# Spacing of the per-tile gate and embedding events (t2, pg, pe and their DVE takes) in the plan of the decoder step

A Trainium2 kernel in raw Bass, reviewed for correctness before it was run.

## The reference

~~~python
import math
import jax, jax.numpy as jnp
from jax import lax
import numpy as np
D_MODEL = 1024
BATCH = 1
SEQ = 512
DEPTH = 1
DEC_BATCH = 8
DEC_SEQ = 1
PAST_LEN = 4096
PAGE_SIZE = 128
PLE_DIM = 256
A_WIDTH = D_MODEL
A_GROUPS = 8
A_GROUP_DIM = A_WIDTH // A_GROUPS
A_CHUNK = 128
GLA_HEADS = 4
GLA_DK = D_MODEL // 2 // GLA_HEADS
GLA_DV = D_MODEL // GLA_HEADS
GLA_RANK = 16
GLA_TAU = 16.0
GLA_CHUNK = 16
PEER_HEADS = 8
PEER_NKEYS = 128
PEER_N = PEER_NKEYS * PEER_NKEYS
PEER_DKEY = 256
PEER_TOPK = 16
PEER_BLOCK = 128
DEEPNORM_ALPHA = (2.0 * DEPTH) ** 0.25
DEEPNORM_BETA = (8.0 * DEPTH) ** -0.25
LN_EPS = 1e-5
IN_SIZES = (A_WIDTH, A_WIDTH, GLA_HEADS * GLA_DK, GLA_HEADS * GLA_DK, GLA_HEADS * GLA_DV, GLA_HEADS * GLA_DV, GLA_RANK, D_MODEL, D_MODEL)
IN_COLS = sum(IN_SIZES)
kernel_name = 'hybrid_gmlp_gla_peer_decoder_step'
def _layernorm(x, g, b):
    xf = x.astype(jnp.float32)
    mu = jnp.mean(xf, axis=-1, keepdims=True)
    var = jnp.mean(jnp.square(xf - mu), axis=-1, keepdims=True)
    return ((xf - mu) * lax.rsqrt(var + LN_EPS) * g + b).astype(x.dtype)
def _chunk_spatial_gate(u, v, w_s, b_s):
    bsz, L, _ = v.shape
    c = min(L, A_CHUNK)
    n = L // c
    mask = jnp.tril(jnp.ones((c, c), dtype=bool))
    w = jnp.where(mask, w_s[:, :c, :c], 0)
    vc = v.reshape(bsz, n, c, A_GROUPS, A_GROUP_DIM)
    z = jnp.einsum('gts,bnsgd->bntgd', w, vc) + b_s[:, :c].T[:, :, None]
    return u * z.reshape(bsz, L, A_WIDTH)
def _gla_chunk(S, qkvg):
    q, k, v, g = qkvg
    c = q.shape[1]
    b = jnp.cumsum(g, axis=1)
    o_inter = jnp.einsum('bthk,bhkv->bthv', q * jnp.exp(b), S)
    mask = jnp.tril(jnp.ones((c, c), dtype=bool))[None, :, :, None, None]
    diff = b[:, :, None] - b[:, None, :]
    decay = jnp.where(mask, jnp.exp(jnp.minimum(diff, 0.0)), 0.0)
    att = jnp.einsum('bthk,bshk,btshk->bhts', q, k, decay)
    o = o_inter + jnp.einsum('bhts,bshv->bthv', att, v)
    b_last = b[:, -1]
    S_new = jnp.exp(b_last)[..., None] * S + jnp.einsum('bshk,bshv->bhkv', k * jnp.exp(b_last[:, None] - b), v)
    return S_new, o
def _gla(q, k, v, g, S0):
    bsz, L = q.shape[:2]
    c = math.gcd(L, GLA_CHUNK)
    n = L // c
    def to_chunks(t):
        return jnp.moveaxis(t.reshape(bsz, n, c, *t.shape[2:]), 1, 0)
    S_fin, o = lax.scan(_gla_chunk, S0, (to_chunks(q), to_chunks(k), to_chunks(v), to_chunks(g)))
    o = jnp.moveaxis(o, 0, 1).reshape(bsz, L, GLA_HEADS, GLA_DV)
    return o, S_fin
def _peer(x, w_q, keys, u_tab, v_tab):
    bsz, L, d = x.shape
    T = bsz * L
    blk = math.gcd(T, PEER_BLOCK)
    half = PEER_DKEY // 2
    keys_f = keys.astype(jnp.float32)
    def block(xb):
        q = (xb @ w_q).reshape(blk, PEER_HEADS, 2, half).astype(jnp.float32)
        mu = jnp.mean(q, axis=-1, keepdims=True)
        q = (q - mu) * lax.rsqrt(jnp.mean(jnp.square(q - mu), axis=-1, keepdims=True) + LN_EPS)
        s = jnp.einsum('thpd,hpnd->thpn', q, keys_f)
        s1, i1 = lax.top_k(s[:, :, 0], PEER_TOPK)
        s2, i2 = lax.top_k(s[:, :, 1], PEER_TOPK)
        cand = (s1[..., :, None] + s2[..., None, :]).reshape(blk, PEER_HEADS, PEER_TOPK * PEER_TOPK)
        sc, ci = lax.top_k(cand, PEER_TOPK)
        e1 = jnp.take_along_axis(i1, ci // PEER_TOPK, axis=-1)
        e2 = jnp.take_along_axis(i2, ci % PEER_TOPK, axis=-1)
        idx = e1 * PEER_NKEYS + e2
        gate = jax.nn.softmax(sc, axis=-1)
        h = jax.nn.gelu(jnp.einsum('thkd,td->thk', u_tab[idx], xb).astype(jnp.float32))
        w = (gate * h).astype(xb.dtype)
        return jnp.einsum('thk,thkd->td', w, v_tab[idx])
    y = lax.map(block, x.reshape(T // blk, blk, d))
    return y.reshape(bsz, L, d)
def _layer(x, p, S0, w_in, w_s, b_s, ln_v_g, ln_v_b, w_gk, b_gk, gla_norm_g, w_br_a, w_br_b, w_o,
           ln1_g, ln1_b, peer_wq, peer_keys, peer_u, peer_v, ln2_g, ln2_b, w_pe, w_pg):
    bsz, L, _ = x.shape
    proj = x @ w_in
    splits = np.cumsum(IN_SIZES)[:-1].tolist()
    ua, va, q, k, v, r, gk_low, g_a, g_b = jnp.split(proj, splits, axis=-1)
    va_n = _layernorm(jax.nn.gelu(va), ln_v_g, ln_v_b)
    y_a = _chunk_spatial_gate(jax.nn.gelu(ua), va_n, w_s, b_s)
    qf = q.reshape(bsz, L, GLA_HEADS, GLA_DK).astype(jnp.float32) * (GLA_DK ** -0.5)
    kf = k.reshape(bsz, L, GLA_HEADS, GLA_DK).astype(jnp.float32)
    vf = v.reshape(bsz, L, GLA_HEADS, GLA_DV).astype(jnp.float32)
    log_a = jax.nn.log_sigmoid((gk_low @ w_gk + b_gk).astype(jnp.float32)).reshape(bsz, L, GLA_HEADS, GLA_DK) / GLA_TAU
    o, S_new = _gla(qf, kf, vf, log_a, S0.astype(jnp.float32))
    o = o * lax.rsqrt(jnp.mean(jnp.square(o), axis=-1, keepdims=True) + LN_EPS) * gla_norm_g.astype(jnp.float32)
    y_b = jax.nn.silu(r) * o.reshape(bsz, L, GLA_HEADS * GLA_DV).astype(x.dtype)
    m = jax.nn.sigmoid(g_a) * (y_a @ w_br_a) + jax.nn.sigmoid(g_b) * (y_b @ w_br_b)
    x1 = _layernorm(DEEPNORM_ALPHA * x + m @ w_o, ln1_g, ln1_b)
    x2 = _layernorm(DEEPNORM_ALPHA * x1 + _peer(x1, peer_wq, peer_keys, peer_u, peer_v), ln2_g, ln2_b)
    x3 = x2 + (p @ w_pe) * jax.nn.sigmoid(x2 @ w_pg)
    c = min(L, A_CHUNK)
    return x3, S_new, va_n[:, L - c:]
def setup_inputs(seed: int = 0) -> dict:
    key = jax.random.key(seed)
    ks = jax.random.split(key, 32)
    def nrm(k, shape, scale):
        return jax.random.normal(k, shape, jnp.float32) * scale
    return {
        'x_prompt': nrm(ks[0], (BATCH, SEQ, D_MODEL), 1.0),
        'x_sample': nrm(ks[1], (DEC_BATCH, DEC_SEQ, D_MODEL), 1.0),
        'state_gla': nrm(ks[2], (DEPTH, DEC_BATCH, GLA_HEADS, GLA_DK, GLA_DV), 0.5),
        'p_prompt': nrm(ks[3], (DEPTH, BATCH, SEQ, PLE_DIM), 1.0),
        'p_sample': nrm(ks[4], (DEPTH, DEC_BATCH, DEC_SEQ, PLE_DIM), 1.0),
        'w_in': nrm(ks[5], (DEPTH, D_MODEL, IN_COLS), D_MODEL ** -0.5),
        'w_s': nrm(ks[6], (DEPTH, A_GROUPS, A_CHUNK, A_CHUNK), A_CHUNK ** -0.5),
        'b_s': 1.0 + nrm(ks[7], (DEPTH, A_GROUPS, A_CHUNK), 0.1),
        'ln_v_g': 1.0 + nrm(ks[8], (DEPTH, A_WIDTH), 0.05),
        'ln_v_b': nrm(ks[9], (DEPTH, A_WIDTH), 0.02),
        'w_gk': nrm(ks[10], (DEPTH, GLA_RANK, GLA_HEADS * GLA_DK), GLA_RANK ** -0.5),
        'b_gk': nrm(ks[11], (DEPTH, GLA_HEADS * GLA_DK), 0.1),
        'gla_norm_g': 1.0 + nrm(ks[12], (DEPTH, GLA_DV), 0.05),
        'w_br_a': nrm(ks[13], (DEPTH, A_WIDTH, D_MODEL), A_WIDTH ** -0.5),
        'w_br_b': nrm(ks[14], (DEPTH, GLA_HEADS * GLA_DV, D_MODEL), (GLA_HEADS * GLA_DV) ** -0.5),
        'w_o': nrm(ks[15], (DEPTH, D_MODEL, D_MODEL), DEEPNORM_BETA * D_MODEL ** -0.5),
        'ln1_g': 1.0 + nrm(ks[16], (DEPTH, D_MODEL), 0.05),
        'ln1_b': nrm(ks[17], (DEPTH, D_MODEL), 0.02),
        'peer_wq': nrm(ks[18], (DEPTH, D_MODEL, PEER_HEADS * PEER_DKEY), D_MODEL ** -0.5),
        'peer_keys': nrm(ks[19], (DEPTH, PEER_HEADS, 2, PEER_NKEYS, PEER_DKEY // 2), (PEER_DKEY // 2) ** -0.5),
        'peer_u': nrm(ks[20], (DEPTH, PEER_N, D_MODEL), D_MODEL ** -0.5),
        'peer_v': nrm(ks[21], (DEPTH, PEER_N, D_MODEL), DEEPNORM_BETA),
        'ln2_g': 1.0 + nrm(ks[22], (DEPTH, D_MODEL), 0.05),
        'ln2_b': nrm(ks[23], (DEPTH, D_MODEL), 0.02),
        'w_pe': nrm(ks[24], (DEPTH, PLE_DIM, D_MODEL), PLE_DIM ** -0.5),
        'w_pg': nrm(ks[25], (DEPTH, D_MODEL, D_MODEL), D_MODEL ** -0.5),
    }
def reference(x_prompt, x_sample, state_gla, p_prompt, p_sample, w_in, w_s, b_s, ln_v_g, ln_v_b, w_gk, b_gk,
              gla_norm_g, w_br_a, w_br_b, w_o, ln1_g, ln1_b, peer_wq, peer_keys, peer_u, peer_v, ln2_g, ln2_b,
              w_pe, w_pg):
    yp, ys = x_prompt, x_sample
    gla_p, gla_s, cv_p, cv_s = [], [], [], []
    for i in range(DEPTH):
        params = (w_in[i], w_s[i], b_s[i], ln_v_g[i], ln_v_b[i], w_gk[i], b_gk[i], gla_norm_g[i], w_br_a[i],
                  w_br_b[i], w_o[i], ln1_g[i], ln1_b[i], peer_wq[i], peer_keys[i], peer_u[i], peer_v[i],
                  ln2_g[i], ln2_b[i], w_pe[i], w_pg[i])
        s0_prompt = jnp.zeros((x_prompt.shape[0], GLA_HEADS, GLA_DK, GLA_DV), jnp.float32)
        yp, sp, vp = _layer(yp, p_prompt[i], s0_prompt, *params)
        ys, ss, vs = _layer(ys, p_sample[i], state_gla[i], *params)
        gla_p.append(sp)
        gla_s.append(ss)
        cv_p.append(vp)
        cv_s.append(vs)
    return (yp, ys, jnp.stack(gla_p), jnp.stack(gla_s), jnp.stack(cv_p), jnp.stack(cv_s))
_drawn_inputs = setup_inputs
def setup_inputs(seed=0):
    import zlib
    import numpy as np
    out = dict(_drawn_inputs(seed))
    spreads = {}
    factors = {'ln_v_b': 2.857, 'ln2_b': 3.224}
    for name, (base, spread) in spreads.items():
        noise = np.random.default_rng([zlib.crc32(name.encode()), seed]).standard_normal(out[name].shape)
        drawn = base * np.exp(spread * noise) if base else spread * noise
        out[name] = __import__('jax').numpy.asarray(drawn.astype(out[name].dtype))
    for name, factor in factors.items():
        out[name] = (out[name] * factor).astype(out[name].dtype)
    return out
~~~

## The kernel before

This version passed the check below.

Parts that the change does not touch are left out, as marked.

~~~python
import math
from contextlib import ExitStack
import concourse.bass as bass
from concourse import mybir
F32 = mybir.dt.float32
U32 = mybir.dt.uint32
ALU = mybir.AluOpType
ACT = mybir.ActivationFunctionType
AX = mybir.AxisListType
D = 1024
T, S = 512, 8
N = T + S
NT = T // 128
KC = D // 128
G = 8
H, DK, DV, RANK = 4, 128, 256, 16
PH, NK, TOPK = 8, 128, 16
SLOTS = PH * TOPK
EPS = 1e-5
ALPHA = 2.0 ** 0.25
TAU = 16.0
NEG = -3.0e38
BC = 256
BLOCKS = [f"{name}{i}" for name, width in (("q", H * DK), ("k", H * DK), ("v", D), ("va", D), ("ua", D), ("r", D),
                                           ("ga", D), ("gb", D), ("bra", D), ("brb", D)) for i in range(width // BC)]
TILES = ((0, 1), (2, 3, NT))
NG = (256, 256 + S)
CW = 256 + S
RING = 4
ROUTE_PARTS = 7
AHEAD = 4
ITERS = NT * PH
UB, VB = 6, 8
LAG = 4
LATE, END = 15, ITERS - 1
FIRST_SUMS = {(1, 3): 0, (1, 6): 4, (1, 10): 8, (1, 15): 12}
FIRST_V = {(0, k + 2): k for k in range(VB)} | {(1, k + 1): k for k in range(VB, 12)} | {(1, k + 2): k for k in (12, 13)} | {
    (2, k - 14): k for k in (14, 15)}
X2_OF_FIRST = 2 * PH
PAIR = 2 * TOPK
SAMPLE_ROUTES_AT = 19
SAMPLE_DOTS_AT, SAMPLE_SUMS_AT = 26, 28
REST_AT = {0: 18, 1: 20, 2: 27, NT: 30}
def group(j):
    return 0 if j < 2 else 1
def rows(j):
    return 128 if j < NT else S
def cols(j):
    return slice(128 * j, 128 * j + rows(j))
def local(j):
    return slice(128 * (j % 2), 128 * (j % 2) + 128) if j < NT else slice(256, CW)
def columns(g, name):
    return [("job", g, name, i, c) for i in range(2 if name in ("q", "k") else 4) for c in range(2)]
def natural(g, name, i):
    return [("job", g, name, i, j) for j in TILES[g]]
def weave(a, b):
    out, done = [], 0
    for i, e in enumerate(a):
        out.append(e)
        upto = (i + 1) * len(b) // len(a)
        out += b[done:upto]
        done = upto
    return out
def spread_norm(name):
    return [("job", 1, name, i, c) for i in range(2) for c in range(2)]
def mixers(g):
    j0, j1 = TILES[g][:2]
    q = columns(g, "q")
    low, decay = [("job", g, "low", 0)], [("job", g, "decay", h) for h in range(H)]
    v = [natural(g, "v", i) for i in range(4)]
    if g:
        out = q + columns(g, "k") + low + v[0] + decay + [("soft", g)] + v[1] + [("scan", g)] + v[2] + [("decays", j0)]
        out += v[3] + [("decays", j1), ("decays", NT)]
    else:
        out = low + q[:2] + decay + [("soft", g)] + q[2:] + [("scan", g)] + columns(g, "k")
        out += v[0] + [("decays", j0)] + v[1] + [("decays", j1)] + v[2] + v[3]
    r = columns(g, "r")
    att, o, kv, ot = ({j: [("job", g, name, i, j) for i in range(2)] for j in TILES[g]} for name in ("att", "o", "kv", "ot"))
    out += [att[j0][0], r[0], o[j0][0], kv[j0][0], att[j0][1], r[1], r[2], o[j0][1], kv[j0][1], att[j1][0], r[3], r[4],
            o[j1][0], kv[j1][0], ("rms", j0), att[j1][1], r[5], r[6], o[j1][1], kv[j1][1], r[7], ("rms", j1)]
    gb = columns(g, "gb")
    gb = gb[4:] + gb[:4]
    if g:
        out += ot[j0] + [("job", g, "sk", 0, NT)] + gb[:1] + ot[j1]
        for h in range(H):
            out += [("head", h)] + [("job", g, "outer", h, pair) for pair in range(4)] + [("query", h)]
            out += gb[2 * h + 1:min(2 * h + 2, 7)] + [("job", g, "os", h, NT)] + gb[2 * h + 2:min(2 * h + 3, 7)]
        va = [natural(g, "va", i) for i in range(4)]
        out += [("rms", NT)] + gb[7:] + va[0] + ot[NT] + va[1] + va[2] + va[3]
    else:
        out += ot[j0] + gb[:1] + ot[j1] + gb[1:]
    out += columns(g, "brb")
    if g:
        out += spread_norm("normv")
    if not g:
        for i in range(4):
            out += natural(g, "va", i)
    ua = columns(g, "ua")
    vln = [("vln", j, part) for j in TILES[g] for part in range(2)]
    out += weave(ua, vln)
    out += weave(columns(g, "ga"), [("job", g, "z", half, j) for j in TILES[g] for half in range(2)])
    out += weave(columns(g, "bra"), spread_norm("norm1")) if g else columns(g, "bra")
    return out
def out_rows(g):
    return [("job", g, "wo", i, j) for i in range(4) for j in TILES[g]]
def queries(g):
    return [("job", g, "wq", i, j) for i in range(PH) for j in TILES[g]]
def cost(e):
    if e[0] == "x1":
        return 3.5
    if e[0] == "job":
        return {"low": 1.5, "decay": 1.0, "wo": 3.8, "wq": 3.8, "att": 1.2, "o": 1.6, "kv": 1.0, "ot": 1.0, "z": 2.0,
                "outer": 1.4, "os": 3.2, "sk": 1.0, "t1": 1.0, "t2": 1.0, "normv": 0.9, "norm1": 0.9}.get(e[2], 3.6)
    return 1.0
def spread_over(events, first, last):
    table, total, run = {}, sum(cost(e) for e in events), 0.0
    start = first[0] * TOPK + first[1]
    n = last[0] * TOPK + last[1] - start + 1
    for e in events:
        at = start + min(int(run / total * n), n - 1)
        table.setdefault(divmod(at, TOPK), []).append(e)
        run += cost(e)
    return table
def turn(g, name, j):
    return [("job", g, name, half, j) for half in range(2)]
def rest(j):
    return turn(1, "t2", j) + [("job", 1, w, s, j) for s in range(4) for w in ("pg", "pe")]
def choice(j, h):
    parts = [("route", j, h, part) for part in range(ROUTE_PARTS)]
    return parts[:2] + [("q turn", j, h), ("scores", j, h)] + parts[2:]
DENSE = [(2, 6), (NT, 0), (2, 7), (NT, 1), (3, 0), (3, 1), (3, 2)]
def choices_at():
    table = {}
    def put(events, step, slots):
        for e, k in zip(events, slots):
            table.setdefault(divmod(TOPK * step + k, TOPK), []).append(e)
    for r in range(1, ITERS):
        if divmod(r, PH) in DENSE:
            continue
        if r == 1:
            put(choice(0, 1)[6:], -1, (1, 3, 5))
        elif r == 2:
            put(choice(0, 2), -1, (9, 10, 11, 12, 13, 14, 16, 18, 20))
        elif r == 3:
            put(choice(0, 3), 0, (0, 2, 6, 10, 17, 19, 20, 22, 24))
        elif r == 4:
            put(choice(0, 4), 1, (4, 5, 9, 11, 14, 15, 17, 19, 21))
        elif r == 2 * PH:
            put(choice(*divmod(r, PH)), r - 3, (7, 9, 11, 13, 15, 16, 17, 19, 21))
        else:
            put(choice(*divmod(r, PH)), r - 3, (0, 2, 6, 10, 13, 14, 16, 18, 20))
    for m, at in enumerate(DENSE):
        put(choice(*at), SAMPLE_ROUTES_AT, [11 * m + k for k in (0, 1, 3, 5, 7, 8, 8, 9, 10)])
    put([("samples",)], SAMPLE_ROUTES_AT, (11 * DENSE.index((NT, 1)) + 11,))
    return table
def plan():
    x1 = [[("x1", j, part) for part in range(2)] for j in range(NT + 1)]
    wo = [[("job", 0, "wo", i, j) for i in range(4)] for j in TILES[0]]
    wq = [("job", 0, "wq", i, j) for j in TILES[0] for i in range(PH)]
    first, second = choice(0, 0), choice(0, 1)
    out = mixers(0) + wo[0] + x1[0] + wo[1][:1] + turn(0, "t1", 0) + wq[:1] + first[:2] + wq[1:2] + first[2:4]
    out += second[:2] + first[4:5] + second[2:3] + first[5:] + wo[1][1:2] + second[3:4] + wo[1][2:3] + second[4:5]
    out += wo[1][3:] + wq[2:3] + second[5:6]
    close = out_rows(1) + [e for j in TILES[1] for e in x1[j]]
    close += [e for j in TILES[1] for e in turn(1, "t1", j)]
    wq2 = queries(1)
    behind = spread_over(wq[3:PH] + turn(0, "t1", 1) + wq[PH:] + mixers(1) + close + wq2[:1], (-1, 0), (13, 6))
    behind.update(spread_over(wq2[1:], (13, 10), (15, 15)))
    behind.setdefault((END, 10), []).append(("order", NT - 1))
    for k, e in enumerate(spread_norm("norm2")):
        behind[LATE, 2 + 2 * k] = behind.get((LATE, 2 + 2 * k), []) + [e]
    takes = {}
    for (n, k), events in behind.items():
        for e in events:
            if e[:3] == ("job", 1, "wo"):
                takes.setdefault(divmod(TOPK * n + k + 1, TOPK), []).append(("take", e))
    for at, events in takes.items():
        behind[at] = events + behind.get(at, [])
    for j, at in REST_AT.items():
        behind.setdefault((at, 1), []).append(("order", j))
        for k, e in enumerate(rest(j)):
            behind.setdefault((at, k + 2), []).append(e)
            if e[2] == "pe":
                behind.setdefault((at, k + 4), []).append(("take", e))
    for part, e in enumerate(x1[1]):
        behind[-1, 6 + 2 * part] = [e] + behind.get((-1, 6 + 2 * part), [])
    choices = choices_at()
    for n in range(-1, ITERS + 2):
        for k in range(TOPK if n <= ITERS else LAG):
            if n == SAMPLE_DOTS_AT and k % 2 == 0:
                out.append(("sample dot", k // 2))
            if n == SAMPLE_SUMS_AT and k == 0:
                out.append(("sample weights",))
            if n == SAMPLE_SUMS_AT and k in (6, 7, 14, 15):
                out.append(("job", 1, "ssum", k % 2, k // 8))
            if n == SAMPLE_SUMS_AT + 1 and k in (5, 7):
                out.append(("x2", NT, k // 2 - 2))
            if n + 1 < ITERS:
                out.append(("dots", n + 1, k))
            if PH < n < ITERS and n % PH == 1 and k == LAG:
                out.append(("y", n // PH - 1))
            if 2 * PH < n < ITERS and n % PH == 1 and k in (5, 7):
                out.append(("x2", n // PH - 1, k // 2 - 2))
            if n == X2_OF_FIRST and k in (9, 11):
                out.append(("x2", 0, k // 2 - 4))
            if n in range(ITERS) and k == (0 if n == 1 else 1):
                out.append(("gelu", n))
            if n in range(ITERS) and k == (1 if n == 1 else 3):
                out.append(("weights", n))
                if n % 2:
                    out.append(("spread", n // 2))
            d = FIRST_SUMS.get((n, k), TOPK * (n - 1) + k - 3 - LAG)
            if d % 4 == 0 and d in range(ITERS * TOPK) and (d >= TOPK or (n, k) in FIRST_SUMS):
                out.append(("sums", *divmod(d, TOPK)))
            b = (TOPK * (n - SAMPLE_DOTS_AT) + k + 1) // 2
            if k % 2 and b in range(S):
                out += [("job", 1, "row", b, s) for s in range(2)]
            out += choices.get((n, k), [])
            out += behind.get((n, k), [])
    out += [("embed",)] + [("x2", NT - 1, part) for part in range(2)]
    for half, e in enumerate(turn(1, "t2", NT - 1)):
        out += [e, ("gate start", half)]
    out += [e for i in range(4) for e in (("job", 1, "pg", i, NT - 1), ("gate", i))]
    return out
PLAN = plan()
JOB = {e: n for n, e in enumerate(e for e in PLAN if e[0] == "job")}
ON_DVE = ("kv", "ot", "outer", "brb", "z", "bra", "wo", "pe", "row", "ssum")
ACT_DONE = {e: n + 1 for n, e in enumerate(e for e in JOB if e[2] not in ON_DVE)}
DVE_DONE = {e: n + 1 for n, e in enumerate(e for e in JOB if e[2] in ON_DVE)}
JOB_AT = list(JOB)
BANKS = 3
FIRST = 32 - S
HELD_BLOCKS = [("wo", i, half) for i in range(2) for half in range(2)] + [("wq", 0, 0), ("wq", 0, 1), ("wq", 1, 0), ("wq", 3, 1)]
HELD_FROM = {("job", 0, "va", i, 1): i for i in range(4)}
HELD_FROM.update({("job", 0, "ua", 3, 1): 4, ("job", 0, "ga", 3, 1): 5, ("job", 0, "z", 1, 1): 6, ("job", 0, "bra", 3, 1): 7})
def stream_of(g):
    names = ("q", "k", "v", "r", "gb", "va", "brb", "ua", "ga", "bra") if g else ("q", "k", "v", "r", "gb", "brb", "va", "ua", "ga", "bra")
    order = [(name, 2 if name in ("q", "k") else 4) for name in names]
    out = [(g, name, i) for name, n in order for i in ((2, 3, 0, 1) if name == "gb" else range(n))]
    if g:
        out += [(g, "wo", i, half) for i in range(2) for half in range(2)]
    return out + [(g, "wq", i, half) for i in range(PH // 2) for half in range(2) if g or ("wq", i, half) not in HELD_BLOCKS]
STREAM = stream_of(0) + stream_of(1)
AT = {b: s for s, b in enumerate(STREAM)}
HELD = {b: n for n, b in enumerate(HELD_BLOCKS)}
def last_job(b):
    return max(n for e, n in JOB.items() if e[1:3] == b[:2] and e[3] // (2 if b[1] in ("wo", "wq") else 1) == b[2])
def numbers(keys):
    return {k: n for n, k in enumerate(keys)}
ROUTE = numbers(e[1:3] for e in PLAN if e[0] == "route" and e[3] == 0)
LN = numbers(e[:2] for e in PLAN if e[0] in ("vln", "x1", "x2") and e[2] == 0)
X2 = numbers(e[1] for e in PLAN if e[0] == "x2" and e[2] == 0)
REST = numbers(e[4] for e in PLAN if e[0] == "job" and e[2:4] == ("pg", 3))
PT_IN = {j: 16 * (REST[j] + 1) for j in REST}
U_SAMPLE, V_SAMPLE = (SAMPLE_DOTS_AT + 1) * TOPK, (SAMPLE_SUMS_AT - 1) * TOPK
def u_number(n, k):
    before = k // 2 + 1 if n == SAMPLE_DOTS_AT + 1 else S if n > SAMPLE_DOTS_AT else 0
    return n * TOPK + k + before
def u_sample(b):
    return U_SAMPLE + 3 * b
def v_number(n, k):
    before = 4 * (1 + k // 8) if n == SAMPLE_SUMS_AT - 1 else S if n >= SAMPLE_SUMS_AT else 0
    return n * TOPK + k + before
def v_sample(b):
    return V_SAMPLE + b % 4 + 12 * (b // 4)
def places(first, total, more, until={}):
    free, out, uses, holder = list(range(first)), [], {}, {}
    for m in range(total):
        free = [slot for slot in more.get(m, []) + free if m < until.get(slot, total)]
        slot = free.pop(0)
        out.append((slot, uses.get(slot, 0), holder.get(slot)))
        uses[slot], holder[slot] = uses.get(slot, 0) + 1, m
        free.append(slot)
    return out
U_LATE, V_LATE, V_END = u_number(LATE + 1, 0), v_number(LATE - 1, 0), v_number(END - 1, 4)
EARLY_FROM, EARLY_TO = u_number(1, 3), u_number(5, 0)
EARLY = [UB + 2, UB + 3]
U_PLACE = places(UB, u_number(ITERS - 1, TOPK - 1) + 1, {EARLY_FROM: EARLY, U_LATE: [UB, UB + 1]},
                 {slot: EARLY_TO for slot in EARLY})
U_LAST = sorted((m, slot) for slot, m in {p[0]: m for m, p in enumerate(U_PLACE)}.items() if slot not in EARLY)
V_PLACE = places(VB, v_number(ITERS - 1, TOPK - 1) + 1,
                 {V_LATE: [VB], V_END: [VB + 1 + slot for _, slot in U_LAST]})
def tokens_of(k):
    return 8 * (k % 4) + k // 4
def decoder_step(nc, x_all, x_t, state, p_t, w_blk, w_gkl, w_gk, b_gk, ws_t, ws0, b_s, lnv_g, lnv_b, gn_g,
                 w_o, ln1_g, ln1_b, w_q, keys_t, u_tab, v_tab, ln2_g, ln2_b, w_pe, w_pg,
                 y_all, st_p, st_s, cv_p, cv_s):
    with ExitStack() as ctx:
        def sem(name):
            return ctx.enter_context(nc.semaphore(name))
        def tensor(name, shape, dt=F32):
            return ctx.enter_context(nc.sbuf_tensor(name, shape, dt))
        WORDS = 51944
        base = -(-nc.sbuf_base // 32) * 32
        tensor("arena", [128, WORDS])
        assert nc.sbuf_base == base + 4 * WORDS, (nc.sbuf_base, base)
        placed = []
        def at(off, *shape, dtype=F32):
            n = math.prod(shape)
            assert off + n <= WORDS, (off, n)
            placed.append(off)
            t = nc.alloc_sbuf_tensor_at(f"at{off}_{len(placed)}", [128, *shape], dtype, offset=base + 4 * off)
            return t[(slice(None),) * (1 + len(shape))]
        place = [0]
        def room(n):
            place[0] += n
            return place[0] - n
        def take(*shape):
            return at(room(math.prod(shape)), *shape)
        TW = KC * CW
        O_RING = room(RING * 2048)
        ring = [at(O_RING + 2048 * i, KC, BC) for i in range(RING)]
        ring_wide = [at(O_RING + 2048 * i, KC // 2, 512) for i in range(RING)]
        keysT = take(2 * PH, NK)
        O_X1 = room((NT + 1) * D)
        x1 = at(O_X1, NT + 1, D)
        O_LNA = room(2 * D)
        lna_g, lna_b = at(O_LNA, D), at(O_LNA + D, D)
        ln2g, ln2b = lna_g, lna_b
        O_WS = place[0]
        wsT = take(G, 128)
        Sst = take(H, DV)
        gkl, wgk = take(CW)[0:RANK], take(H * DK)[0:RANK]
        gl = take(KC, RANK)
        bsrow = take(G * 128)[0:1]
        ubuf = [take(D) for _ in range(UB)]
        vbuf = [take(D) for _ in range(VB)]
        O_HELD = place[0] - 4 * 2048
        held_wide = [at(O_HELD + 2048 * i, KC // 2, 512) for i in range(4)]
        assert 4 * 2048 <= VB * D
        O_PAD = place[0]
        wpadV = [take(PAIR, 32) for _ in range(2)]
        Q = [take(PH, 256) for _ in range(2)]
        onehot = take(2, TOPK, TOPK)
        scores = onehot.rearrange("p a b c -> p (a b c)")[:, 0:2 * NK].rearrange("p (a b) -> p a b", a=2)
        cand = onehot.rearrange("p a b c -> p (a b c)")[:, 2 * NK:2 * NK + TOPK * TOPK]
        qT = take(2, 128)
        O_X, O_QK, O_R = room(TW), room(TW), room(TW)
        xT, qkT, rT = (at(o, KC, CW) for o in (O_X, O_QK, O_R))
        gbT, x1T, uaT = qkT, qkT, rT
        held_wide += [at(o, KC // 2, 512) for o in (O_PAD, O_X, O_X1 + 2 * D, O_R)]
        O_L = room(2592)
        logT, gaT = at(O_L, H, CW), at(O_L, KC, CW)
        Ep, Em = at(O_L + H * CW, H, 128), at(O_L + H * CW + 512, H, 128)
        o_at = O_L + H * CW
        oN = [at(o_at, H, DV), at(O_X1 + 2 * D, H, DV)]
        attS, knat = at(o_at + 1024, 2, 128), at(o_at + 1280, 2, 128)
        knatS = at(o_at + 1024, H, 128)[0:S]
        kpad = at(O_L, S, 128)[0:S]
        S0 = [at(O_X1 + 2 * D, S, DV), at(O_LNA, S, DV)]
        mask, ones = take(128), take(128)
        aP = take(128)
        assert place[0] == WORDS, place[0]
        wpg = [at(O_RING, KC, 512), at(O_QK, KC, 512)]
        sg, pT, p_read = at(O_RING + 4096, D), at(O_RING + 5120, 2, 128), at(O_RING + 5376, 2, 128)
        wpe = at(O_X, 2, D)
        x2T = at(O_L, KC, 128)
        idxS, gatesS = at(O_L + 1024, 2, TOPK, dtype=U32), at(O_L + 1056, 2, TOPK)
        idxT, gateT = at(O_L + 1088, PAIR, dtype=U32), at(O_L + 1120, PAIR)
        wpad = at(O_L + 1280, S, S)
        hS, aS = (at(O_L + 1344 + S * i, S) for i in range(2))
        qS = at(O_L + 1392, 2, 256)
        vbuf.append(at(O_WS, D))
        ubuf += [at(O_WS + D + D * i, D) for i in range(2)]
        vbuf += ubuf
        ubuf += [at(O_LNA + D * i, D) for i in range(2)]
        z_bias = Q[1].rearrange("p a b -> p (a b)")[:, 0:G * 128].rearrange("p (a b) -> p a b", a=G)
        hS2 = at(O_L + 1376, 2, S)
        def values(j):
            return x1[:, 2 + j % 2, :] if j < NT else x1[:, NT, :]
        def q_of(j, h):
            return Q[j % 2][:, h, :] if j < NT else qS[:, h, :]
        ident = tensor("ident", [128, 128])
        idx = tensor("idx", [128, AHEAD, TOPK], U32)
        gates = tensor("gates", [128, AHEAD, TOPK])
        wgt, wT = tensor("wgt", [128, 2, PAIR]), tensor("wT", [128, 2, PAIR])
        idxV = [tensor(f"idxV{i}", [128, PAIR], U32) for i in range(4)]
        vals, e12 = (tensor(n, [128, 2, TOPK]) for n in ("vals", "e12"))
        abf = vals
        inds, abu = (tensor(n, [128, 2, TOPK], U32) for n in ("inds", "abu"))
        indf = tensor("indf", [128, 2, TOPK])
        top, ex, iota16 = (tensor(n, [128, TOPK]) for n in ("top", "ex", "iota16"))
        topi = tensor("topi", [128, TOPK], U32)
        iotau = tensor("iotau", [128, TOPK], U32)
# ... lines 385 to 398 left out
        Y = ctx.enter_context(nc.psum_tensor("Y", [128, 2, 512], F32))
        PJ = ctx.enter_context(nc.psum_tensor("PJ", [128, BANKS, 512], F32))
        R = ctx.enter_context(nc.psum_tensor("R", [128, 512], F32))
        XD = ctx.enter_context(nc.psum_tensor("XD", [128, 1024], F32))
# ... lines 403 to 429 left out
        def _(sp):
# ... lines 431 to 470 left out
            for s, b in enumerate(STREAM):
                both.setdefault(last_job(b), []).append(s)
            rest_order = list(REST)
            for e in PLAN:
# ... lines 475 to 558 left out
        def _(pool):
# ... lines 560 to 586 left out
            for n in range(-1, ITERS + 2):
# ... lines 588 to 593 left out
                if n + 1 < ITERS:
                    pool.wait_ge(route_ok, ROUTE[divmod(n + 1, PH)] + 1)
                if n == SAMPLE_DOTS_AT:
                    pool.wait_ge(ids_ok, 2)
# ... lines 598 to 600 left out
                for k in range(TOPK if n <= ITERS else LAG):
# ... lines 602 to 605 left out
                    at_v = FIRST_V.get((n, k), TOPK * (n - 1) + k - LAG)
                    m, i = divmod(at_v, TOPK)
                    if m not in range(ITERS) or m == 0 and (n, k) not in FIRST_V:
                        continue
# ... lines 610 to 799 left out
        def _(v):
# ... lines 801 to 1103 left out
            for e in PLAN:
                what, args = e[0], e[1:]
                if what == "job":
                    if e in DVE_DONE and e[2] not in ("row", "pe") and e[1:3] != (1, "wo"):
                        combine(e)
                    if e[2] == "att":
                        v.wait_ge(pj_done, JOB[e] + 1)
                        v.tensor_tensor(attS, PJ[:, JOB[e] % BANKS, 0:256].rearrange("p (a b) -> p a b", a=2),
                                        mask.unsqueeze(1).broadcast_to([128, 2, 128]), ALU.mult).then_inc(att_ok, 1)
                elif what == "take":
                    combine(args[0])
                elif what == "scan":
# ... lines 1116 to 1399 left out
def kernel(**inputs):
# ... lines 1401 to 1411 left out
    for name in BLOCKS:
# ... lines 1413 to 1417 left out
        else:
            src, c = w_in, starts[kind] + BC * i
        blocks.append(chunked(src[:, c:c + BC], BC)[0])
    x_all = np.concatenate([a["x_prompt"][0], a["x_sample"][:, 0]])
    p_all = np.concatenate([a["p_prompt"][0, 0], a["p_sample"][0, :, 0]])
# ... lines 1423 to 1448 left out
    for name, t in ins.items():
        arrays[f"in_{name}"] = np.ascontiguousarray(t)
        aps.append(nc.dram_tensor(f"in_{name}", t.shape, F32, kind="ExternalInput").ap())
    for name, shape in outs.items():
        aps.append(nc.dram_tensor(f"out_{name}", shape, F32, kind="ExternalOutput").ap())
# ... lines 1454 to 1461 left out
~~~

## The change

The work that closes a finished tile is ten projection jobs: two transposes `t2`, then four `pg` and four `pe` jobs. It used to be packed into consecutive slots of one step of the PEER loop. The change puts these jobs two slots apart for the prompt tiles, so that they run over into the next step and load PE, ACT and DVE more evenly beside the dots and sums. Each `take` of a `pe` job still comes two slots after the job, and the sample tile keeps its dense spacing.

~~~diff
--- before.py
+++ after.py
@@ -177,12 +177,13 @@
     for at, events in takes.items():
         behind[at] = events + behind.get(at, [])
     for j, at in REST_AT.items():
         behind.setdefault((at, 1), []).append(("order", j))
+        step = 1 if j == NT else 2
         for k, e in enumerate(rest(j)):
-            behind.setdefault((at, k + 2), []).append(e)
+            behind.setdefault(divmod(TOPK * at + step * k + 2, TOPK), []).append(e)
             if e[2] == "pe":
-                behind.setdefault((at, k + 4), []).append(("take", e))
+                behind.setdefault(divmod(TOPK * at + step * k + 4, TOPK), []).append(("take", e))
     for part, e in enumerate(x1[1]):
         behind[-1, 6 + 2 * part] = [e] + behind.get((-1, 6 + 2 * part), [])
     choices = choices_at()
     for n in range(-1, ITERS + 2):
~~~

## The check

The check is the build for the chip, then a run in the instruction-level simulator with its race detector on. The run must end, and the outputs must be finite and agree with the reference within bounds. The ways it can end:

A. it passes
B. a data race: two accesses to the same memory (SBUF, PSUM or DRAM) that nothing orders, a PSUM bank conflict among them
C. a semaphore race: a wait that different increments can meet, or an increment or clear that is not ordered with a wait and can change what the wait sees
D. deadlock or hang: instructions wait on each other for ever, whether the build finds the cycle, the simulator stops, or the run times out
E. NaN or inf turns up in an output or on the way
F. wrong values: finite, but they differ from the reference by more than the check allows
G. a read of memory that was never written or still holds another tile's data, or an access out of bounds
H. the build refuses the kernel: no space, an operand or instruction that the hardware rules do not allow, or a check of the builder such as low-precision accumulation
I. the chip stops the program with an error

## The review, before the run

The change only moves events in `PLAN`. SP, ACT, DVE and PE walk that list, and `JOB`, `ACT_DONE` and `DVE_DONE` are derived from it. The question is whether each derived count still matches the order in which an engine really works.

**New positions.** `rest(j)` has indices 0–9, with `pe` at 3, 5, 7 and 9. Jobs go to slot 2k+2 and takes to 2k+4. The last `pe` is at slot 20, which is (at+1, 4), and its take is at slot 22, which is (at+1, 6). Where a take shares a slot with the next `pg`, the take was appended first. That is safe.

**Tiles 0 and 1 (steps 18–19 and 20–21).** The last takes are at (19,6) and (21,6). The other jobs end with step 15, and the rows start at (25,15), so no other job falls between. The dense choices from step 19 are not jobs and leave the PJ numbering alone. Tile 0 finishes before `order` of tile 1 at (20,1), so `x2T`, `sg` and `pT` are reused in the same order as before.

**Values buffers.** The closing jobs of tile 0 use slot 0 of `x1`, not slot 2, which ("y", 2) overwrites at (25,4), well after (19,6). This is safe.

**Rows.** They run from (25,15) to (26,13), and the last sample dot is at (26,14). Tile 2 starts at (27,1). This is safe.

**Sample tile.** `step = 1` keeps step 30 as it was, and x2 of the samples is at (29,5) and (29,7). This is safe.

**Tile 2 (step 27) deserves the least trust.** It now reaches into step 28, where `n == SAMPLE_SUMS_AT and k in (6, 7, 14, 15)` issues the `ssum` jobs. Its last `pe` is at (28,4) and the take is at (28,6). Within one slot the plan appends `ssum` near the top and `out += behind.get((n, k), [])` at the end. The order is therefore:

- (28,4): job pe3, number n
- (28,6): job ssum(0,0), number n+1, then take(pe3)
- (28,7): job ssum(1,0), number n+2
- (28,14): job ssum(0,1), number n+3

`DVE_DONE` numbers DVE jobs in job order, so pe3 gets x+1 and ssum(0,0) gets x+2. The DVE loop combines an `ssum` where its job stands, because only `row`, `pe` and group 1 `wo` are excepted. `pe` waits for `combine(args[0])` under "take". DVE therefore combines ssum(0,0) first, and that increment brings the count to x+1. The take of pe3 only brings x+2. The old schedule had its last take at (27,13), so the two orders agreed.

With `BANKS = 3`, ssum(0,1) uses the bank of pe3. The PE-side wait is left out of the listing, but the tables imply that it waits for `DVE_DONE` of job n, which is x+1. The ssum(0,0) combine satisfies that while DVE has still to read pe3. PE may then write a bank that DVE is about to read. The Trainium skill's PSUM page says that the hardware does not arbitrate such an overlap and that an engine pair must be ordered by bank and quadrant.

**Other edges that might order it.** ssum(1,0) reuses the bank of pg3, an ACT job, and ssum(0,0) that of pe2, taken at (28,2). The sample rows 4–7 are gathered around pool step (28,12). With eight U slots that needs the dot at plan slot (28,4), before the take. The sums at (28,7) and (28,11) use weights spread in step 27. The scores at (28,10) need `qT`; its copy is not shown and would help only if it was itself ordered after the take. No visible line closes the gap.

**Deadlock.** Of the takes, ssum(0,0) needs only that of pe2, so its combine need not wait for the pe3 take and no cycle appears. The total number of increments is unchanged.

**Shapes, dtypes, numerics.** These are unchanged. With lucky timing the values could even be right, but the missing order remains for the race detector. A hidden builder assertion on the order of combines is possible.

Chances: A 10%, B 76%, C 4%, D 2%, E 0.5%, F 4%, G 0.5%, H 2.5%, I 0.5%.

Forecast: B.

## The result

The version failed with a data race.

~~~text
RaceCondition: Single-core race (core 0)
READ(at4096_67_115) without proper synchronization with prior op WRITE(at4096_67_115) which is DVE instruction #2530, but this READ is only synchronized with DVE instructions through #2527.
Prior Instruction I-10258 : DVE TensorTensor wait:S[pj_act]>=231 out=[dt.float32@at4096_67_115_set+768:[[1024, 128], [1, 256]]] in=[dt.float32@at4096_67_115_set+768:[[1024, 128], [1, 256]], dt.float32@PJ_set:[[1536, 128], [1, 256]]] op=AluOpType.mult  update:S[pj_dve]++1
Current Instruction I-10260 : DVE TensorTensor wait:S[pj_dve]>=124 out=[dt.float32@at10240_10_58_set+2816:[[5120, 128], [1, 256]]] in=[dt.float32@at10240_10_58_set+2816:[[5120, 128], [1, 256]], dt.float32@at4096_67_115_set+768:[[1024, 128], [1, 256]]] op=AluOpType.add  update:S[x3_ok]++1
~~~

## The repair

A later version passed the same check. Against the failing version:

~~~diff
--- before.py
+++ after.py
@@ -176,19 +176,19 @@
                 takes.setdefault(divmod(TOPK * n + k + 1, TOPK), []).append(("take", e))
     for at, events in takes.items():
         behind[at] = events + behind.get(at, [])
     for j, at in REST_AT.items():
         behind.setdefault((at, 1), []).append(("order", j))
         step = 1 if j == NT else 2
         for k, e in enumerate(rest(j)):
             behind.setdefault(divmod(TOPK * at + step * k + 2, TOPK), []).append(e)
             if e[2] == "pe":
-                behind.setdefault(divmod(TOPK * at + step * k + 4, TOPK), []).append(("take", e))
+                behind.setdefault(divmod(TOPK * at + step * k + 5 - step, TOPK), []).append(("take", e))
     for part, e in enumerate(x1[1]):
         behind[-1, 6 + 2 * part] = [e] + behind.get((-1, 6 + 2 * part), [])
     choices = choices_at()
     for n in range(-1, ITERS + 2):
         for k in range(TOPK if n <= ITERS else LAG):
             if n == SAMPLE_DOTS_AT and k % 2 == 0:
                 out.append(("sample dot", k // 2))
             if n == SAMPLE_SUMS_AT and k == 0:
                 out.append(("sample weights",))
~~~

## Why

**Cause.** DVE numbers its PJ results in one order and produces them in another. `DVE_DONE = {e: n + 1 for n, e in enumerate(e for e in JOB if e[2] in ON_DVE)}` numbers the jobs by their place in `PLAN`. The DVE loop combines most DVE jobs where they stand, but a `pe` job only at its `take`: `elif what == "take":` then `combine(args[0])`. A count on `pj_dve` therefore means the intended job only while takes keep job order.

**Slots.** For tile 2, `at` is 27 and `step` is 2. The fourth `pe` has index 9 in `rest(j)`, so its job goes to slot 2·9+2 = 20, which is (28, 4). Its take goes to 2·9+4 = 22, which is (28, 6). At (28, 6) the plan also appends `out.append(("job", 1, "ssum", k % 2, k // 8))`, ahead of `out += behind.get((n, k), [])`. Job order is pe3, ssum(0,0). DVE order is ssum(0,0), pe3.

**The numbers.** Counting DVE jobs in plan order:
- Group 0 has 36: kv 4, ot 4, brb 8, z 4, bra 8, wo 8.
- Group 1 has 60: kv 4, ot 6, outer 16, brb 8, z 6, bra 8, wo 12.
- The `pe` jobs of tiles 0 and 1 add 8 and the rows add 16, which makes 120.

The four `pe` jobs of tile 2 are then 121 to 124, and ssum(0,0) is 125. The message has `wait:S[pj_dve]>=124`. The same count over ACT jobs makes pg3 of tile 2 number 231, which is the `wait:S[pj_act]>=231` of the prior instruction. Job pe3 is then number 354 from zero, in bank 0 of three. That fits the `PJ_set` operand without an offset.

**The message.** `at4096` is `sg`, and `+768` is its fourth quarter. The prior instruction multiplies that quarter by the PJ bank. The current one adds it to `x1` at 2816 = 2·1024 + 768, which is `values(2)`. The add waits for 124 in order to follow its own multiply. The combine of ssum(0,0) had already raised `pj_dve` from 123 to 124, so the wait passes on that increment. The multiply, #2530, brings 125, which the add does not wait for. This fits "only synchronized with DVE instructions through #2527".

**Repair.** The only changed line replaces `+ 4` by `+ 5 - step`. With `step` 2 the take lies at 2k+3, so that of pe3 lies at slot 21, (28, 5), before the ssum of (28, 6). DVE order again equals job order, the multiply makes count 124, and the add waits for the right increment. With `step` 1 the offset stays 4, so the sample tile is unchanged. The takes of tiles 0 and 1 also move one slot earlier; no other DVE job fell among them, so that has nothing to do with the fault. The spacing of the jobs is kept.

This cures the collision and does not merely silence the check. The agreement of take order and job order still rests on slot arithmetic, and no assertion on it is printed.

**Not settled.** The body of `combine` is left out, so the wait's link to `DVE_DONE` rests on the matching numbers. That #2527 is the ssum combine is likely, but no line shows it, and #2528 and #2529 are not identified. Whether PE could also have overwritten bank 0 through ssum(0,1) is not shown, since the run stopped at this report.

## On a chip

It can do harm, since the Trainium skill's page "VectorE: DVE Perf Modes" states that the drain between two DVE operations does not make a read after a write on the same engine safe, with stale data measured when no semaphore stood between them. Whether this 256-column multiply and add would go wrong is not shown: the measured cases were a per-partition scalar and the tail of a tile, and one intervening DVE operation removed the effect.

## The review in hindsight

The review was right in the letter and in the cause. The deciding step was "`DVE_DONE` numbers DVE jobs in job order, so pe3 gets x+1 and ssum(0,0) gets x+2", set against the order inside slot (28,6), where the ssum stands ahead of the take. With x = 123 this is the arithmetic of the message.

It placed the damage elsewhere. It expected PE, writing ssum(0,1), to overrun a PSUM bank that DVE still had to read. The tool reported DVE's own add reading `sg` after the multiply of the same take. The body of `combine` is left out above, so the add and its wait could not be read there. Still, the review took the early count to PE alone and did not ask what else on DVE might wait for that job's number.

It left x as a symbol. The job lists in `mixers`, `out_rows`, `rest` and `plan` (group 0 `wo` and the row lines) give 124 for pe3, which would have fixed the value to look for in any wait. Its search for edges that might happen to close the gap did not change the finding.

## What to carry to other kernels

Where a semaphore's target is a job's rank in a plan, check that the engine which increments it finishes the jobs in that rank order; a deferred completion that slides past another job counted on the same semaphore can make the wait pass on the wrong increment. When events are respaced, list the slots of the last ones that spill into the next step and compare them, including the order within one slot, with everything already placed there. Waits of the incrementing engine on its own count are affected as much as those of other engines.
